# A change to a kernel

A Trainium2 kernel in raw Bass. Each change is traced through the code before it is run; then its result is given, and at the end why.

## The inputs

From the reference program:

~~~python
D_MODEL = 1024
BATCH = 1
SEQ = 1024
DEPTH = 1
DN_HEADS = 4
DN_DK = 128
DN_DV = 128
CONV_K = 4
CHUNK = 64
DSA_HEADS = 8
DSA_DH = 64
Q_RANK = 256
KV_RANK = 128
IDX_HEADS = 8
IDX_DIM = 64
TOPK_MAX = 256
Q_BLOCK = 128
NUM_BUCKETS = 32
MAX_DISTANCE = 128
MEM_LEN = 256
X_HEADS = 4
X_DH = D_MODEL // X_HEADS
D_FF = -(-8 * D_MODEL // (3 * 256)) * 256
EPS = 1e-6
DN_QK_W = DN_HEADS * DN_DK
DN_V_W = DN_HEADS * DN_DV
PROJ_SIZES = (DN_QK_W, DN_QK_W, DN_V_W, DN_V_W, DN_HEADS, DN_HEADS, Q_RANK, KV_RANK, IDX_DIM, IDX_HEADS)
PROJ_OUT = sum(PROJ_SIZES)
MIX_WIDTH = DN_V_W + DSA_HEADS * DSA_DH
DEPTH_2 = 2
D_MIX = D_MODEL
FOX_HEADS = 8
FOX_HEAD_DIM = 64
FOX_W = FOX_HEADS * FOX_HEAD_DIM
MLA_HEADS = 8
MLA_NOPE = 64
MLA_ROPE = 32
MLA_V = 64
MLA_W = MLA_HEADS * MLA_V
Q_LORA = 256
KV_LORA = 128
ROPE_THETA = 10000.0
IN_SIZES = (FOX_W, FOX_W, FOX_W, FOX_HEADS, FOX_W,
            Q_LORA, KV_LORA, MLA_ROPE, MLA_W)
_drawn_inputs = setup_inputs
def setup_inputs(seed=0):
    out = dict(first_inputs(seed))
    for name, value in second_inputs(seed + 1).items():
        if name != "x":
            out[name + "_2"] = value
    return out
def setup_inputs(seed=0):
    import zlib
    import numpy as np
    out = dict(_drawn_inputs(seed))
    spreads = {}
    factors = {'dn_norm_g': 6.552,
     'q_norm_g': 4.763,
     'kv_norm_g': 8.0,
     'kidx_ln_g': 4.658,
     'kidx_ln_b': 5.944,
     'g_xattn': 8.0,
     'g_mem': 8.0,
     'g_ffn': 4.178,
     'g_final': 3.095,
     'norm_g_2': 8.0,
     'b_ada_2': 5.47,
     'q_norm_g_2': 8.0,
     'w_uq_2': 2.744,
     'kv_norm_g_2': 8.0,
     'final_g_2': 2.782}
    for name, (base, spread) in spreads.items():
        noise = np.random.default_rng([zlib.crc32(name.encode()), seed]).standard_normal(out[name].shape)
        drawn = base * np.exp(spread * noise) if base else spread * noise
        out[name] = __import__('jax').numpy.asarray(drawn.astype(out[name].dtype))
    for name, factor in factors.items():
        out[name] = (out[name] * factor).astype(out[name].dtype)
    return out
~~~

## The kernel

This version passes the check below. Parts that the changes do not touch are left out, as marked.

~~~python
from contextlib import ExitStack, contextmanager
import numpy as np
import concourse.bass as bass
from concourse import mybir
F32 = mybir.dt.float32
F32R = mybir.dt.float32r
I32 = mybir.dt.int32
BF16 = mybir.dt.bfloat16
ALU = mybir.AluOpType
ACT = mybir.ActivationFunctionType
AX_X = mybir.AxisListType.X
ds = bass.ds
P = 128
BANK = 512
SEQ = 1024
D = 1024
KD = D // P
NT = SEQ // P
HALVES = SEQ // BANK
EPS = 1e-6
DN_HEADS, DN_DK = 4, 128
DN_W = DN_HEADS * DN_DK
CONV_K = 4
H8, DH = 8, 64
PAIRS = H8 // 2
Q_RANK, KV_RANK = 256, 128
KQ = Q_RANK // P
IDX_DIM = 64
TOPK = 256
NUM_BUCKETS, MAX_DISTANCE = 32, 128
MEM = 256
# ... lines 32 to 37 left out
QK = NOPE + ROPE
# ... lines 39 to 56 left out
TAKEN = -3e38
LEVELS = 7
BAND = 2 * P
HANKEL = BAND + P
# ... lines 61 to 89 left out
def wait(eng, sem, value):
    if not isinstance(value, int) or value > 0:
        eng.wait_ge(sem, value)
# ... lines 93 to 103 left out
    def __init__(self, eng, sem):
        self.eng, self.sem, self.n = eng, sem, 0
# ... lines 106 to 109 left out
class Stage:
    def __init__(self, nc, scope):
        self.nc, self.scope, self.sems = nc, scope, []
    def sb(self, name, shape, dt=F32):
        return self.scope.enter_context(self.nc.sbuf_tensor(self.nc.get_next_instruction_name() + name, shape, dt))
    def ps(self, name, shape):
        return self.scope.enter_context(self.nc.psum_tensor(self.nc.get_next_instruction_name() + name, shape, F32))
    def sem(self, name):
        s = self.scope.enter_context(self.nc.semaphore(self.nc.get_next_instruction_name() + name))
        self.sems.append(s)
        return s
    def two(self, name):
        return [self.sem(f"{name}0"), self.sem(f"{name}1")]
# ... lines 123 to 131 left out
        st = Stage(nc, scope)
# ... lines 133 to 137 left out
    def __init__(self, weights):
        self.w = weights
# ... lines 140 to 144 left out
    def __init__(self, sem):
        self.sem = sem
# ... lines 147 to 149 left out
    def __init__(self, st, nc, kt, dmas, ones, other=None, width=P, ahead=None):
        self.nc, self.kt, self.ones, self.made = nc, kt, ones, ahead is not None
        self.mark = st.sb("w_mark", [P, 2]) if self.made else None
        if other is None:
            self.raw = [st.sb(f"w_raw{s}", [P, kt * width]) for s in range(2)]
            first = 1 if self.made else 0
            self.hi = [st.sb(f"w_hi{s}", [P, kt * width], F32R) for s in range(first, 2)]
            self.lo = [st.sb(f"w_lo{s}", [P, kt * width], F32R) for s in range(first, 2)]
            if self.made:
                self.hi, self.lo = [ahead[0]] + self.hi, [ahead[1]] + self.lo
        else:
            self.raw, self.hi, self.lo = other.raw, other.hi, other.lo
        self.loaded, self.rounded = st.two("w_loaded"), st.two("w_rounded")
        self.ready, self.used = st.two("w_ready"), st.two("w_used")
        self.steps, self.dmas = Slots([1] * len(dmas)), Slots(dmas)
# ... lines 165 to 168 left out
    def load(self, sp, i, b, cols, pieces, kt=None):
# ... lines 170 to 174 left out
        for at, n, src in pieces:
# ... lines 176 to 191 left out
    def multiply(self, pe, i, b, cols, out, hi, lo, kt=None, norm=None):
# ... lines 193 to 212 left out
def tiled(ap, n):
    return ap.unsqueeze(1).to_broadcast([ap.shape[0], n, ap.shape[1]])
def load_stage(nc, const, src, tiles, dst, small, row_sums):
    with stage(nc) as st:
        rows = [st.sb(f"rows{s}", [P, D]) for s in range(2)]
# ... lines 218 to 221 left out
        row_in, turned, copied = st.two("row_in"), st.two("turned"), st.two("copied")
# ... lines 223 to 260 left out
    def __init__(self, st, nc, const, tiles, scale, diag, groups=1, psum=None):
        self.nc, self.const, self.tiles, self.scale, self.groups, self.slots = nc, const, tiles, scale, groups, len(diag)
        self.var, self.root, self.inv, self.fix = (st.sb(f"{n}_tok", [P, groups * tiles]) for n in ("var", "root", "inv", "fix"))
        self.diag = [d[:, 0:tiles * P].rearrange("p (t n) -> p t n", t=tiles) for d in diag]
        self.sums, self.wide = psum or (st.ps("token_sums", [P, groups * tiles])[:, :], [st.ps(f"spread{s}", [P, tiles * P])[:, :] for s in range(self.slots)])
        self.row_sums = None
        self.summed, self.scaled, self.rooted = st.sem("summed"), st.sem("scaled_sums"), st.sem("rooted")
        self.step, self.diag_ready, self.spread = st.sem("root_step"), st.sem("diag_ready"), st.sem("spread")
# ... lines 269 to 271 left out
            last = self.nc.tensor.matmul(self.sums[:, ds(at, 1)], squares[:, t * P:(t + 1) * P], self.const["c_ones"][:, 0:1], start=True, stop=True)
# ... lines 273 to 283 left out
        v, own = self.nc.vector, Own(dve, self.step)
# ... lines 285 to 297 left out
        diag, size = self.diag[g % self.slots].rearrange("p t n -> p (t n)"), self.tiles * P
        for at in range(0, size, BANK):
            part = slice(at, min(at + BANK, size))
            last = self.nc.tensor.matmul(self.wide[g % self.slots][:, part], self.const["c_ones"][:, :], diag[:, part], start=True, stop=True)
        last.then_inc(self.spread, 1)
class Normed:
    def __init__(self, st, nc, const, src, kt, n, gain, hi=None, lo=None, out=None, shift=None, scratch=None, psum=None, ssq=None, on_dve=False, row_sums=None):
        self.on_dve, self.ident = on_dve, const["c_ident"][:, :]
        self.nc, self.src, self.kt, self.gain, self.hi, self.lo, self.out, self.shift = nc, src, kt, gain, hi, lo, out, shift
        scratch = scratch or [st.sb(f"norm_scratch{s}", [P, n])[:, :] for s in range(5)]
        self.sq, self.ssq, self.normed, self.summed = scratch[0:2], scratch[2], scratch[0:4], ssq is not None or row_sums is not None
        if ssq is not None:
            self.ssq = ssq[:, :]
        self.ir = self.make_root(st, nc, const, n // P, 1.0 / (kt * P), [scratch[4]], psum and (psum[0], [psum[1]]))
        self.row_sums = self.ir.row_sums = row_sums
        self.squared, self.added = st.two("squared"), st.sem("added")
        self.scaled, self.rounded, self.split = st.sem("scaled"), st.sem("rounded"), st.two("split")
    def make_root(self, st, nc, const, tiles, scale, diag, psum):
        return InverseRoot(st, nc, const, tiles, scale, diag, psum=psum)
# ... lines 317 to 390 left out
    def __init__(self, st, nc, const, src, kt, n, gain, hi, lo, shift, scratch, ssq, first_gain, ssq_gained):
        super().__init__(st, nc, const, src, kt, n, gain, hi=hi, lo=lo, shift=shift, scratch=scratch, ssq=ssq)
        self.const, self.ssq_gained, self.first_gain, self.second_gain = const, ssq_gained, first_gain, gain
        self.gain = st.sb("gains_of_both", [P, kt])
        self.first_diag = scratch[0].rearrange("p (t n) -> p t n", n=P)
        self.gains_set, self.vars_set, self.first_ready, self.first_spread, self.first_done = (st.sem(n) for n in (
            "gains_set", "vars_set", "first_ready", "first_spread", "first_done"))
    def make_root(self, st, nc, const, tiles, scale, diag, psum):
        return InverseRoot(st, nc, const, tiles, scale, diag, groups=2, psum=psum)
# ... lines 400 to 422 left out
        diag = self.first_diag.rearrange("p t n -> p (t n)")
        for at in range(0, SEQ, BANK):
            last = self.nc.tensor.matmul(self.ir.wide[0][:, at:at + BANK], self.const["c_ones"][:, :], diag[:, at:at + BANK], start=True, stop=True)
# ... lines 426 to 431 left out
def norm_stage(nc, const, norms, ssq_out=None):
# ... lines 433 to 435 left out
        sums = SquareSums(st, nc, norms[0].out, ssq_out) if tiles else None
# ... lines 437 to 474 left out
    def __init__(self, st, nc, x_T, ssq, sq=None):
        self.nc, self.x_T, self.ssq = nc, x_T, ssq
        self.sq = sq or [st.sb(f"sum_sq{s}", [P, SEQ])[:, :] for s in range(2)]
        self.squared, self.added = st.two("sum_squared"), st.sem("sum_added")
# ... lines 479 to 491 left out
        rows = [st.sb(f"rows{s}", [P, D]) for s in range(2)]
# ... lines 493 to 495 left out
        gain_in, turned, scaled, stored = st.sem("gain_in"), st.two("turned"), st.two("scaled"), st.two("stored")
# ... lines 497 to 529 left out
    def __init__(self, st, nc, const, src, gain, hi, lo):
        self.nc, self.const, self.src = nc, const, src
        self.rows = [st.sb(f"m_rows{s}", [P, D]) for s in range(MEM // P)]
        self.m_T = st.sb("m_T", [P, KD, MEM])
        self.tps, sums, wide = st.ps("m_tps", [P, KD, P]), st.ps("m_sums", [P, BANK]), st.ps("m_wide", [P, BANK])
        self.row_in, self.turned, self.copied = st.two("m_row_in"), st.sem("m_turned"), st.sem("m_copied")
        self.norm = Normed(st, nc, const, src=self.m_T, kt=KD, n=MEM, gain=gain, hi=hi, lo=lo, psum=(sums[:, 0:MEM // P], wide[:, 0:MEM]), on_dve=True)
# ... lines 537 to 569 left out
def project_stage(nc, const, w, y_T, hi, lo, x_T, ssq, gate=None, saved=None, ahead=None, memory=None):
# ... lines 571 to 631 left out
class BlockAhead:
    def __init__(self, st, nc, const, w, ahead):
        self.nc, self.ones, self.w, (self.hi, self.lo) = nc, const["c_ones"], w, ahead
        self.raw = st.sb("ahead_raw", [P, KD * P])
        self.loaded, self.rounded = st.sem("ahead_loaded"), st.sem("ahead_rounded")
    def sp(self, sp):
        sp.dma_start(self.raw[:, :].rearrange("p (k n) -> p k n", k=KD), cols_of(self.w, 0, P)).then_inc(self.loaded, 16)
    def pool(self, pool):
        pool.wait_ge(self.loaded, 16)
        PIECE = 2 * P
# ... lines 642 to 686 left out
            nc.gpsimd.tensor_tensor(d_hi[s][:, :], d_raw[s][:, :], const["c_ones"][:, 0:1].to_broadcast([P, D]), ALU.mult).then_inc(d_rounded[s], 1)
# ... lines 688 to 787 left out
                        nc.gpsimd.tensor_tensor(ssq_gained, gained[0], const["c_ones"][:, 0:1].to_broadcast([P, SEQ]), ALU.mult).then_inc(g_added, 1)
# ... lines 789 to 827 left out
    def __init__(self, st, nc, dram, turns_T, spare):
        self.nc, self.dram, self.turns_T = nc, dram, turns_T
        self.pos, self.ang, self.sin = spare
        self.freq, self.sign = st.sb("rope_freq", [P, 1]), st.sb("rope_sign", [P, 1])
        self.table_in, self.step, self.sines = st.sem("rope_in"), st.sem("rope_step"), st.sem("rope_sines")
# ... lines 833 to 844 left out
        own, v, ang, turns, sin = Own(dve, self.step), self.nc.vector, self.ang, self.pos, self.sin
# ... lines 846 to 863 left out
class Modulation:
# ... lines 865 to 867 left out
    def __init__(self, st, nc, dram, mods, raw, c_row):
        self.nc, self.dram, self.raw, self.c_row = nc, dram, raw, c_row
        self.mod, self.norm_gain, self.gain = mods
        self.w = dram["w_ada_2"].rearrange("l n k -> (l n) k")
        self.sums, self.part = st.sb("ada_sums", [P, LAYERS, self.TILES]), st.sb("ada_part", [P, self.SLOTS])
        self.bias = st.sb("ada_bias", [P, LAYERS, self.TILES])
        self.small_in, self.acted, self.gathered, self.biased = (st.sem(f"ada_{n}") for n in ("small_in", "acted", "gathered", "biased"))
        self.loaded, self.summed = ([st.sem(f"ada_{n}{s}") for s in range(self.SLOTS)] for n in ("loaded", "summed"))
# ... lines 876 to 887 left out
    def dve(self, dve, turn, slots):
# ... lines 889 to 895 left out
        if slots[-1] == self.SLOTS - 1:
            for s in range(self.SLOTS):
                dve.wait_ge(self.summed[s], turn + 1)
            sums = self.sums[:, :, :].rearrange("p l n -> p (l n)")
            self.nc.vector.tensor_copy(sums[:, ds(self.SLOTS * turn, self.SLOTS)], self.part[:, :]).then_inc(self.gathered, 1)
    def finish(self, dve):
        own = Own(dve, self.biased)
        dve.wait_ge(self.gathered, self.TURNS)
        own(self.nc.vector.tensor_tensor(self.mod[:, :, :], self.sums[:, :, :], self.bias[:, :, :], ALU.add))
        own(self.nc.vector.scalar_tensor_tensor(out=self.gain[:, :, :], in0=self.mod[:, :, KD:2 * KD], scalar=1.0, in1=self.norm_gain[:, :, :],
                                                op0=ALU.add, op1=ALU.mult))
class Softmax:
    def __init__(self, st, nc, const, heads, widths, dv, probs, probs_T, mask=None, sparse=None, grid=None, order=None, turned=False):
        self.nc, self.const, self.widths, self.dv, self.mask, self.sparse = nc, const, widths, dv, mask, sparse
        self.nt = len(widths)
        self.tiles = order or list(range(self.nt))
        self.n = n = heads * self.nt
        assert n % 4 == 0
        self.S = [st.ps(f"S{s}", [P, HALVES, BANK]) for s in range(2)]
        self.PT = st.ps("PT", [P, HALVES, BANK])
        self.O = st.ps("O", [P, 2, BANK])
        self.probs, self.probs_T = probs, probs_T
        self.neg_max, self.sums, self.inv = st.sb("neg_max", [P, 4]), st.sb("sums", [P, 4]), st.sb("inv", [P, 4])
        self.scores_ready, self.max_ready, self.probs_ready = st.two("scores_ready"), st.two("max_ready"), st.two("probs_ready")
        self.turned, self.summed, self.o_copied = st.two("probs_turned"), st.two("summed"), st.two("o_copied")
        self.copied_lo, self.copied_hi = st.sem("copied_lo"), st.sem("copied_hi")
        self.masked, self.inverted = st.sem("masked"), st.sem("inverted")
        self.scores_read = st.two("scores_read") if sparse or grid else self.probs_ready
        self.grid = grid
        self.ahead = 3 if grid else 2
        self.depth = len(probs)
        self.feature_major = turned
        if turned:
            self.diag, self.diag_ready, self.gated = [st.sb(f"diag{s}", [P, P]) for s in range(2)], st.two("diag_ready"), st.sem("y_gated")
        if grid:
            self.shifted = st.sem("shifted")
            self.on_grid, self.rest, self.factors = st.two("on_grid"), st.two("rest"), st.two("factors")
        self.steps = Slots([1] * n)
        self.wide = [int(self.unit(u)[3] > BANK) for u in range(n)]
# ... lines 935 to 940 left out
        nc, before, after = self.nc, self.steps.before, self.steps.after
# ... lines 942 to 967 left out
                last = nc.tensor.matmul(self.rows_of(head, s, P), self.const["c_ones"][:, 0:self.dv], self.diag[s][:, :], start=True, stop=True)
# ... lines 969 to 978 left out
    def dve(self, dve, i, out, far=None):
        nc, before, after = self.nc, self.steps.before, self.steps.after
        def maximum(u):
# ... lines 982 to 994 left out
            elif self.mask is not None:
                diag = src[:, w - P:w]
# ... lines 997 to 1058 left out
    def act(self, act, i):
        nc, before, after = self.nc, self.steps.before, self.steps.after
        def exponential(u):
# ... lines 1062 to 1071 left out
            nc.scalar.activation(self.probs[u % self.depth][:, 0:w], src[:, 0:w], ACT.Exp, bias=self.neg_max[:, u % 4:u % 4 + 1],
                                 accum_out=self.sums[:, u % 4:u % 4 + 1]).then_inc(self.probs_ready[s], 1)
# ... lines 1074 to 1099 left out
def blocks_stage(nc, const, hi, lo, blocks, save=None, norm=None):
    with stage(nc) as st:
# ... lines 1102 to 1104 left out
        copied, saved = st.two("copied"), st.sem("saved")
# ... lines 1106 to 1143 left out
def gates_stage(nc, const, w, b_f, hi, lo, y_T, scratch, norm, key_rope, turns_T, save, first):
    half, R, R_SWAPPED = ROPE // 2, slice(NOPE, QK), slice(QK, P)
    blocks = [C_FG + i * P for i in range(PAIRS)] + [C_MG + i * P for i in range(PAIRS)]
    with stage(nc) as st:
# ... lines 1148 to 1150 left out
        forget = Forget(st, nc, b_f, const, scratch, acc[0], sw.used[0])
        turned = st.sb("turned_k", [QK, SEQ])
        gated, rotated, saved = st.two("gated"), st.sem("key_rotated"), st.sem("x_saved")
        flat = lambda t: t.rearrange("p h n -> p (h n)")
        with nc.Block() as block:
# ... lines 1156 to 1177 left out
            def _(pe):
                norm.pe(pe, acc[1][:, 0, :])
                for b in range(1 + len(blocks)):
                    if b == 2:
                        pe.wait_ge(forget.softplus, 1)
# ... lines 1183 to 1196 left out
            def _(dve):
# ... lines 1198 to 1201 left out
                v.tensor_tensor(turned[R, :], flat(acc[0][R_SWAPPED, :, :]), turns_T[R_SWAPPED, :], ALU.mult).then_inc(rotated, 1)
# ... lines 1203 to 1205 left out
                v.tensor_tensor(turned[R, :], key_rope[R, :], turned[R, :], ALU.add).then_inc(rotated, 1)
                dve.wait_ge(rotated, 3)
                for at in range(0, P, ROPE):
                    v.tensor_scalar(key_rope[at:at + ROPE, :], turned[R, :], QK ** -0.5, None, ALU.mult)
                forget.dve(dve)
                if first is not None:
                    norm.dve_first(dve)
class Forget:
# ... lines 1214 to 1230 stand in the diff
        act.wait_ge(self.used, 1)
        own(nc.scalar.activation(z[:, :], self.acc[0:H8, :, :].rearrange("p h n -> p (h n)"), ACT.Identity, bias=self.bias[:, :]))
        own(nc.scalar.activation(t[:, :], z[:, :], ACT.Abs))
        own(nc.scalar.activation(t[:, :], t[:, :], ACT.Exp, scale=-1.0))
        own(nc.scalar.activation(t[:, :], t[:, :], ACT.Ln, bias=self.const["c_ones"][0:H8, 0:1]))
    def dve(self, dve):
        own, v, m, cum = Own(dve, self.running), self.nc.vector, self.m, self.cum
        dve.wait_ge(self.softplus, 4)
# ... lines 1239 to 1246 stand in the diff
        self.raw = [st.sb(f"w_raw{s}", [P, kt, P]) for s in range(slots)]
        self.hi = [st.sb(f"w_hi{s}", [P, kt, P], F32R) for s in range(slots)]
        self.lo = [st.sb(f"w_lo{s}", [P, kt, P], F32R) for s in range(slots)]
        self.loaded = [st.sem(f"w_loaded{s}") for s in range(slots)]
        self.rounded, self.ready = st.sem("w_rounded"), st.sem("w_ready")
        self.done, self.out = st.sem("half_done"), st.sem("half_out")
        self.dmas = [sum(pieces[n % slots:n + 1:slots]) for n in range(len(pieces))]
# ... lines 1254 to 1258 left out
    def split(self, pool, n, kt):
# ... lines 1260 to 1263 left out
        self.nc.gpsimd.tensor_tensor(hi, raw, self.ones[:, 0:1].to_broadcast([P, kt * P]), ALU.mult).then_inc(self.rounded, 1)
        pool.wait_ge(self.rounded, n + 1)
        self.nc.gpsimd.tensor_tensor(lo, raw, hi.bitcast(F32), ALU.subtract).then_inc(self.ready, 1)
    def multiply(self, pe, m, kt, out, hi, lo):
        n, h = divmod(m, 2)
        s, part = n % self.slots, slice(h * BANK, (h + 1) * BANK)
        pe.wait_ge(self.ready, n + 1)
        for k in range(kt):
            self.nc.tensor.matmul(out, self.hi[s][:, k, :], hi[:, k, part], start=(k == 0), stop=False)
            self.nc.tensor.matmul(out, self.hi[s][:, k, :], lo[:, k, part], start=False, stop=False)
# ... lines 1274 to 1281 stand in the diff
        self.q, self.k = [x_T[:, s, :] for s in (0, 1)], [x_T[:, s, :] for s in (2, 3)]
        self.v_T, self.v_tok = x_T[:, 4, :], x_T[:, 5, :].rearrange("p (t n) -> p t n", n=P)
        self.probs_T = x_T[:, 6:8, :].rearrange("p a (t n) -> p (a t) n", n=2 * P)
        self.probs = [st.sb(f"probs{s}", [P, 2, SEQ]) for s in range(2)]
        self.neg_max, self.sums, self.inv = (st.sb(n, [P, 2, 2]) for n in ("neg_max", "sums", "inv"))
        self.scores_ready, self.masked, self.max_ready = st.sem("scores_ready"), st.sem("masked"), st.sem("max_ready")
        self.probs_ready, self.inverted, self.scaled = st.sem("probs_ready"), st.sem("inverted"), st.sem("scaled")
        self.turned, self.turned_out = st.sem("probs_turned"), st.sem("turned_out")
        self.o_ready, self.y_ready = st.sem("o_ready"), st.sem("y_ready")
    def scores_of(self, u):
        t = u % NT
        if t < NT // 2:
            return self.S[:, 2 * (t % 2):2 * (t % 2) + 2, :]
        return self.S[:, :, :].rearrange("p (h c) n -> p h (c n)", h=2)
    def groups(self, u):
        return (u % NT) // 2 + 1
    def turns_before(self, u):
        return sum(self.groups(v) for v in range(u)) + 2 * (u // NT + 1)
    def v_turns_before(self, i):
        return sum(self.groups(v) for v in range(i * NT)) + 2 * i
# ... lines 1302 to 1308 stand in the diff
                for h in range(2):
                    last = self.nc.tensor.matmul(out[:, h, a:b], stationary(h, t), moving(h, a, b), start=(n == 0), stop=(n == len(terms) - 1))
        last.then_inc(self.scores_ready, 1)
    def pe_turn(self, pe, u):
        t, before, ident = u % NT, self.turns_before(u), self.const["c_ident"][:, :]
        pe.wait_ge(self.scaled, 2 * (u + 1))
        for g in range(self.groups(u)):
# ... lines 1316 to 1320 left out
            last.then_inc(self.turned, 1)
    def pe_turn_v(self, pe, i):
        before = self.v_turns_before(i)
        for g in range(2):
# ... lines 1325 to 1328 left out
            last.then_inc(self.turned, 1)
    def pe_values(self, pe, u):
# ... lines 1331 to 1334 left out
        for k in range(t + 1):
            if k % 2 == 0:
                pe.wait_ge(self.turned_out, before + k // 2 + 1)
            for h in range(2):
                rows = slice(h * DH, (h + 1) * DH)
# ... lines 1340 to 1342 left out
    def act_turn(self, act, u):
        t, before = u % NT, self.turns_before(u)
        for g in range(self.groups(u)):
            n = min(2, t + 1 - 2 * g)
            act.wait_ge(self.turned, before + g + 1)
            self.nc.scalar.activation(self.probs_T[:, 2 * g:2 * g + n, :], self.PT[(before + g) % 2][:, 0:2 * n * P].rearrange("p (k n) -> p k n", k=n), ACT.Copy)\
                .then_inc(self.turned_out, 1)
    def act_turn_v(self, act, i):
        before = self.v_turns_before(i)
        for g in range(2):
# ... lines 1353 to 1362 stand in the diff
        dve.wait_ge(self.scores_ready, u + 1)
        diag = out[:, :, w - P:w]
        self.nc.vector.tensor_tensor(diag, diag, tiled(self.mask, 2), ALU.add).then_inc(self.masked, 1)
# ... lines 1366 to 1371 stand in the diff
        self.nc.vector.reciprocal(self.inv[:, s, :], self.sums[:, s, :]).then_inc(self.inverted, 1)
        dve.wait_ge(self.inverted, u + 1)
        for h in range(2):
            probs = self.probs[s][:, h, 0:w]
            self.nc.vector.tensor_scalar(probs, probs, self.inv[:, s, h:h + 1], None, ALU.mult).then_inc(self.scaled, 1)
# ... lines 1377 to 1379 left out
def fox_stage(nc, const, w, hi, lo, scratch, y_T, x_T, lat, lat_gain, lat_hi, lat_lo):
    LATENT, V, Q, K = range(4)
    columns, k_at = [], []
    for i in range(PAIRS):
# ... lines 1384 to 1386 left out
        k_at.append(2 * (len(columns) - 1))
    FIRST = 6
    N_HALVES = 2 * len(columns)
    LAST = PAIRS - 1
    filler = lambda i, t: FIRST + NT * i + t
    def filled(i, t):
        if (i, t) == (LAST, 0):
            return N_HALVES - 1
# ... lines 1395 to 1404 stand in the diff
            n, h = divmod(m, 2)
            kind, i, _ = columns[n]
            part = slice(h * BANK, (h + 1) * BANK)
            return lat[:, i, part] if kind == LATENT else {V: ph.v_T, Q: ph.q[i % 2], K: ph.k[i % 2]}[kind][:, part]
        NORM = LAST - 1
        raw = [r[:, :, :].rearrange("p k n -> p (k n)") for r in hb.raw]
        last_of = [max(n for n in range(len(columns)) if n % 2 == s) for s in range(2)]
# ... lines 1412 to 1415 left out
        diag = [d.rearrange("p (t n) -> p t n", n=P) for d in (ph.k[0], ph.q[0])]
# ... lines 1417 to 1424 left out
        def latent_sums(pe):
            pe.wait_ge(l_added, 1)
            pe.wait_ge(l_squared, 3)
            pe.wait_ge(hb.out, N_HALVES - 1)
# ... lines 1429 to 1432 left out
        def latent_spread(pe, n):
            g, h = PARTS[n]
            pe.wait_ge(l_diag, g + 1)
            if n == 0:
                pe.wait_ge(hb.out, N_HALVES)
            else:
                pe.wait_ge(l_scaled, parts_done[n - 1])
            nc.tensor.matmul(ph.half[:, :], const["c_ones"][:, :], diag[g][:, 4 * h:4 * h + 4, :].rearrange("p t n -> p (t n)"), start=True, stop=True).then_inc(l_spread, 1)
        def latent_square(act, k):
            act.wait_ge(hb.out, latents_kept)
            if blocks_split[k] > 0:
                act.wait_ge(hb.ready, blocks_split[k])
# ... lines 1445 to 1448 left out
        def latent_round(act, n):
            g, h = PARTS[n]
            act.wait_ge(l_scaled, parts_done[n])
            for k in tiles_of(g):
                nc.scalar.activation(lat_hi[:, k, cut(h)], lat[:, k, cut(h)], ACT.Copy).then_inc(l_rounded, 1)
# ... lines 1454 to 1456 left out
        def latent_var(dve):
            dve.wait_ge(l_summed, 1)
            for g, depth in ((0, KQ * P), (1, P)):
                part = slice(g * NT, (g + 1) * NT)
                nc.vector.tensor_scalar(l_var[:, part], ph.half[:, part], 1.0 / depth, EPS, ALU.mult, ALU.add).then_inc(l_var_set, 1)
        def latent_invert(dve):
# ... lines 1463 to 1469 left out
            for g in range(2):
                v.tensor_tensor(diag[g], tiled(const["c_ident"][:, :], NT), bcast(l_inv[:, g * NT:(g + 1) * NT], P), ALU.mult).then_inc(l_diag, 1)
# ... lines 1472 to 1477 left out
        def latent_rest(dve, n):
            g, h = PARTS[n]
            dve.wait_ge(l_rounded, parts_done[n])
            for k in tiles_of(g):
# ... lines 1482 to 1499 stand in the diff
                    hb.split(pool, n, KD)
            @block.tensor
            def _(pe):
# ... lines 1503 to 1514 stand in the diff
                    if u > 0:
                        ph.pe_turn(pe, u - 1)
                    m = filled(i, t)
                    if (i, t) == (NORM, NT - 1):
                        latent_sums(pe)
                    if m is not None:
                        pe.wait_ge(hb.out, m)
                        if i == LAST:
# ... lines 1523 to 1530 left out
                ph.pe_turn(pe, PAIRS * NT - 1)
                ph.pe_values(pe, PAIRS * NT - 1)
            @block.scalar
# ... lines 1534 to 1541 stand in the diff
                    i, t = divmod(u, NT)
                    if u > 0:
                        ph.act_turn(act, u - 1)
                    ph.act_exp(act, u)
                    if (i, t) == (LAST, 0):
# ... lines 1547 to 1550 left out
                    if m is not None:
# ... lines 1552 to 1554 left out
                    if i == LAST and 2 <= t < 2 + len(PARTS):
                        latent_round(act, t - 2)
                ph.act_turn(act, PAIRS * NT - 1)
            @block.vector
# ... lines 1559 to 1565 stand in the diff
                    elif (i, t) == (NORM, NT - 1):
                        latent_var(dve)
                    elif (i, t) == (LAST, 0):
                        latent_invert(dve)
                    elif i == LAST:
# ... lines 1571 to 1578 left out
def mla_stage(nc, const, dram, layer, q_hi, q_lo, kv_hi, kv_lo, key_rope, turns_T, y_T, x_T, next_w, ahead):
    BK, BQ, BR, BV = range(4)
    HALVES_OF_PAIR = 8
    scale = QK ** -0.5
# ... lines 1583 to 1586 left out
    with stage(nc) as st:
        hb = HalfBlocks(st, nc, const, KQ, [2, 2, 6, 2] * PAIRS, slots=4)
# ... lines 1589 to 1605 left out
        def half_of(m):
            return ph.S[:, m % 4, :] if m < HALVES_OF_PAIR else ph.half[:, :]
        def terms(i):
            rows = lambda h: slice(h * DH, (h + 1) * DH)
            return [(lambda h, t: ph.q[i % 2][rows(h), t * P:(t + 1) * P], lambda h, a, b: ph.k[i % 2][rows(h), a:b]),
                    (lambda h, t: q_rope[i % 2][rows(h), t * P:(t + 1) * P], lambda h, a, b: key_rope[rows(h), a:b])]
        with nc.Block() as block:
# ... lines 1613 to 1623 left out
            def _(pe):
# ... lines 1625 to 1628 left out
                for m in range(HALVES_OF_PAIR):
                    wait(pe, hb.out, m - 3)
                    project(m)
                for u in range(PAIRS * NT):
                    i, t = divmod(u, NT)
                    if t == 0:
                        pe.wait_ge(hb.out, 8 * i + 8 if i == 0 else 8 * i + 6)
# ... lines 1636 to 1638 left out
                    if i + 1 < PAIRS:
                        pe.wait_ge(hb.out, 8 * (i + 1) + t)
# ... lines 1641 to 1643 left out
                    if t == 0:
                        pe.wait_ge(hb.out, 8 * i + 8)
# ... lines 1646 to 1649 left out
            def _(act):
                def keep(m):
                    i, b, part = m // 8, m // 2 % 4, slice(m % 2 * BANK, (m % 2 + 1) * BANK)
                    if b == BR:
                        return
                    act.wait_ge(hb.done, m + 1)
                    act.wait_ge(hb.out, m)
                    dst = {BK: ph.k[i % 2], BQ: ph.q[i % 2], BV: ph.v_T}[b]
                    nc.scalar.activation(dst[:, part], half_of(m), ACT.Copy, scale=scale if b == BK else 1.0).then_inc(hb.out, 1)
# ... lines 1659 to 1671 left out
            def _(dve):
                def rotate(m):
                    i, b, part = m // 8, m // 2 % 4, slice(m % 2 * BANK, (m % 2 + 1) * BANK)
                    if b != BR:
                        return
                    dve.wait_ge(hb.done, m + 1)
                    dve.wait_ge(hb.out, m)
                    nc.vector.tensor_tensor(q_rope[i % 2][:, part], half_of(m), turns_T[:, part], ALU.mult).then_inc(hb.out, 1)
# ... lines 1680 to 1696 left out
def key_index_stage(nc, const, dram, misc_T, key_T, head_w, db_da, bias_rows):
    with stage(nc) as st:
# ... lines 1699 to 1704 left out
        table, bucket, rows = st.sb("table", [NUM_BUCKETS, H8]), st.sb("bucket", [NUM_BUCKETS, HANKEL]), st.sb("rows", [H8, HANKEL])
        rows_hi, rows_lo = (st.sb(n, [H8, HANKEL], F32R) for n in ("rows_hi", "rows_lo"))
        p_rows = st.ps("p_rows", [P, BANK])
        table_in, looked_up, less, stored = st.sem("table_in"), st.sem("looked_up"), st.sem("less"), st.sem("stored")
        small_in, turned, copied = st.sem("small_in"), st.sem("turned"), st.sem("copied")
# ... lines 1710 to 1772 left out
def index_stage(nc, const, dram, q_hi, q_lo, key_T, head_w, mask, masks, hi, lo, y_T, v_T, gates, spare):
# ... lines 1774 to 1781 left out
    with stage(nc) as st:
# ... lines 1783 to 1795 left out
        running = key_T
        acc = [st.ps(f"proj{s}", [P, HALVES, BANK]) for s in range(2)]
        S = [st.ps(f"S{s}", [P, HALVES, BANK]) for s in range(2)]
        beside = S[1][:, HALVES - 1, BANK - 3 * NS:]
        need, below, flips = beside[:, 0:NS], beside[:, NS:2 * NS], beside[:, 2 * NS:3 * NS].bitcast(I32)
        kept = st.two("kept")
        w_in, w_rounded, w_split, q_used, q_ready = (st.sem(n) for n in ("qw_in", "qw_rounded", "qw_split", "q_used", "q_ready"))
        scores_ready, relu_done, weighed, cleared = (st.sem(n) for n in ("scores_ready", "relu_done", "weighed", "cleared"))
        masked, counted, act_counted, cand_set, step = (st.sem(n) for n in ("masked", "counted", "act_counted", "cand_set", "step"))
# ... lines 1805 to 1808 left out
        with nc.Block() as block:
# ... lines 1810 to 1824 left out
            def _(pe):
# ... lines 1826 to 1836 left out
                for u, (n, t, at, w) in enumerate(units):
# ... lines 1838 to 1841 left out
                    for h in range(2):
                        rows = slice(h * IDX_DIM, (h + 1) * IDX_DIM)
# ... lines 1844 to 1973 left out
def sparse_stage(nc, const, dram, q_hi, q_lo, c_T, c_tok, mask, spare, rows, out):
# ... lines 1975 to 1977 left out
    with stage(nc) as st:
# ... lines 1979 to 1990 left out
        S = [st.ps(f"S{s}", [P, HALVES, BANK]) for s in range(2)]
# ... lines 1992 to 2007 left out
        def groups(u):
            return unit(u)[2] // GROUP + 1
# ... lines 2010 to 2265 left out
def delta_inputs_stage(nc, const, dram, raw, q_T, k_T, v_T, db_da, beta, decay):
    Q, K, V = range(3)
# ... lines 2268 to 2775 left out
def cross_stage(nc, const, w_q, w_kv, hi, lo, m_hi, m_lo, y_T, norm, next_w, ahead):
# ... lines 2777 to 2784 left out
    with stage(nc) as st:
        two = lambda n, shape, dt=F32: [st.sb(f"{n}{s}", shape, dt) for s in range(2)]
        w_raw, w_hi, w_lo = two("w_raw", [P, KD, P]), two("w_hi", [P, KD, P], F32R), two("w_lo", [P, KD, P], F32R)
        k_x, v_x, v_tok = two("k_x", [P, KX, MEM]), st.sb("v_x", [P, KX, MEM]), two("v_tok", [P, NM, X_DH])
        probs, grid = ([st.sb(f"{n}{s}", [P, 2, MEM]) for s in range(3)] for n in ("probs", "grid"))
        probs_T = two("probs_T", [P, NM, WIDE])
        top, neg, sums, inv = (st.sb(n, [P, 2, 2]) for n in ("top", "neg", "sums", "inv"))
        acc = [st.ps(f"acc{s}", [P, BANK]) for s in range(2)]
        S, PT, O, VT = st.ps("S", [P, 2, BANK]), st.ps("PT", [P, NM, WIDE]), st.ps("O", [P, KX, WIDE]), st.ps("VT", [P, BANK])
# ... lines 2794 to 2798 left out
        product, inverted, probs_ready = st.sem("product"), st.sem("inverted"), st.sem("probs_ready")
        turned, copied, o_done, o_out = st.sem("turned"), st.sem("copied"), st.sem("o_done"), st.sem("o_out")
# ... lines 2801 to 2813 left out
        with nc.Block() as block:
# ... lines 2815 to 2913 left out
            def _(act):
# ... lines 2915 to 2938 left out
                def copy_turned(u):
                    act.wait_ge(turned, u + 1)
# ... lines 2941 to 2974 left out
            def _(dve):
                v = nc.vector
                def to_grid_of(u):
                    s, o = u % 3, u % 2
                    src, shift, part = S[:, o, :].rearrange("p (t n) -> p t n", t=2), probs[s][:, :, :], grid[s][:, :, :]
                    dve.wait_ge(scored, u + 1)
                    wait(dve, turned, u - 2)
                    for t in range(2):
                        v.tensor_scalar(shift[:, t, :], src[:, t, :], GRID_ROUND, TAKEN, ALU.add, ALU.max, accum_out=top[:, o, t:t + 1]).then_inc(shifted, 1)
                    dve.wait_ge(shifted, 2 * (u + 1))
                    v.tensor_scalar(part, shift, GRID_ROUND, GRID / 2, ALU.subtract, ALU.add).then_inc(gridded, 1)
# ... lines 2986 to 2988 left out
                def divide(u):
                    s, o = u % 3, u % 2
                    dve.wait_ge(exp_done, u + 1)
                    for t in range(2):
                        v.scalar_tensor_tensor(out=probs[s][:, t, :], in0=probs[s][:, t, :], scalar=1.0, in1=grid[s][:, t, :],
                                               op0=ALU.mult, op1=ALU.mult, accum_out=sums[:, o, t:t + 1]).then_inc(product, 1)
                    dve.wait_ge(product, 2 * (u + 1))
                    v.reciprocal(inv[:, o, :], sums[:, o, :]).then_inc(inverted, 1)
                    dve.wait_ge(inverted, u + 1)
                    for t in range(2):
                        v.tensor_scalar(probs[s][:, t, :], probs[s][:, t, :], inv[:, o, t:t + 1], None, ALU.mult).then_inc(probs_ready, 1)
# ... lines 3000 to 3011 left out
def first_mix(nc, dram, const, gains, x_T, y_T, q_hi, q_lo, row_sums):
    with ExitStack() as ctx:
# ... lines 3014 to 3019 left out
        beta, decay = sb("beta", [P, NT, DN_HEADS]), sb("decay", [P, NT, DN_HEADS])
        flat_x = x_T[:, :, :].rearrange("p k n -> p (k n)")
        at = TILE_AT[NT]
        mask, c_T, c_tok, key_T = (flat_x[:, a:b] for a, b in ((0, at), (at, at + SEQ), (at + SEQ, at + 2 * SEQ), (at + 2 * SEQ, at + 3 * SEQ)))
# ... lines 3024 to 3026 left out
        with nc.sbuf_tensor("h_hi", [P, KD, SEQ], F32R) as hi, nc.sbuf_tensor("h_lo", [P, KD, SEQ], F32R) as lo:
# ... lines 3028 to 3033 left out
            ], save=(saved, x_T[:, :, :]), norm=dict(src=x_T, kt=KD, n=SEQ, gain=gains["g_mix"], row_sums=row_sums,
                                                     scratch=[y_T[:, s, :] for s in range(4)] + [v_T[:, 0, :]]))
            norm_stage(nc, const, [
                dict(src=lat[:, 0:KQ, :], kt=KQ, n=SEQ, gain=gains["q_norm_g"], hi=q_hi, lo=q_lo, scratch=[y_T[:, s, :] for s in range(4)] + [v_T[:, 0, :]]),
                dict(src=lat[:, KQ:KQ + 1, :], kt=1, n=SEQ, gain=gains["kv_norm_g"], out=c_T.unsqueeze(1),
                     scratch=[x_T[:, s, :] for s in (0, 1, 2, 3, KD - 1)])])
# ... lines 3040 to 3048 left out
def first_cross(nc, dram, const, gains, x_T, y_T, m_hi, m_lo, ssq):
    spare_y = [y_T[:, s, :] for s in range(5)]
    with nc.sbuf_tensor("ahead_hi", [P, KD * P], F32R) as ahead_hi, nc.sbuf_tensor("ahead_lo", [P, KD * P], F32R) as ahead_lo:
        ahead = ahead_hi[:, :], ahead_lo[:, :]
        with nc.sbuf_tensor("hx_hi", [P, KD, SEQ], F32R) as hi, nc.sbuf_tensor("hx_lo", [P, KD, SEQ], F32R) as lo:
            cross_stage(nc, const, dram["w_xq"][0], dram["w_xkv"][0], hi, lo, m_hi, m_lo, y_T,
                        dict(src=x_T, kt=KD, n=SEQ, gain=gains["g_xattn"], scratch=spare_y, ssq=ssq), dram["w_xo"][0], ahead)
        with nc.sbuf_tensor("yx_hi", [P, KD, SEQ], F32R) as hi, nc.sbuf_tensor("yx_lo", [P, KD, SEQ], F32R) as lo:
            project_stage(nc, const, dram["w_xo"][0], y_T, hi, lo, x_T, ssq, ahead=ahead)
def first_ffn(nc, dram, const, gains, x_T, y_T, mods, turns_T, ssq, ssq_gained):
    with nc.sbuf_tensor("hf_hi", [P, KD, SEQ], F32R) as hi, nc.sbuf_tensor("hf_lo", [P, KD, SEQ], F32R) as lo:
        ffn_stage(nc, const, dram["w_gate"][0], dram["w_up"][0], dram["w_down"][0], hi, lo, x_T,
                  dict(src=x_T, kt=KD, n=SEQ, gain=gains["g_ffn"], scratch=[y_T[:, s, :] for s in range(5)], ssq=ssq),
# ... lines 3062 to 3068 stand in the diff
            mod, gain, lat_gain = mods[0][:, layer, :], mods[2][:, layer, :], lat_gains[:, layer, :]
            first = dict(first_gain=gains["g_final"], ssq_gained=ssq_gained) if layer == 0 else None
            with nc.sbuf_tensor(f"h2_hi{layer}", [P, KD, SEQ], F32R) as h2_hi:
                lat_hi, lat_lo, ahead = h2_hi[:, 0:KQ + 1, :], h2_hi[:, KQ + 1:2 * (KQ + 1), :], (h2_hi[:, KD - 2, :], h2_hi[:, KD - 1, :])
                with nc.sbuf_tensor(f"lat{layer}", [P, KQ + 3, SEQ], F32) as lat:
                    norm = dict(src=x_T, kt=KD, n=SEQ, gain=gain, shift=mod, scratch=[lat[:, s, :] for s in range(KQ + 3)], ssq=ssq)
                    with nc.sbuf_tensor(f"h2_lo{layer}", [P, KD, SEQ], F32R) as lo:
                        gates_stage(nc, const, w, dram["b_f_2"][layer], h2_hi, lo, y_T, scratch, norm, lat[:, KQ + 2, :], turns_T, (saved, x_T[:, :, :]), first)
# ... lines 3077 to 3099 left out
def columns(a):
# ... lines 3101 to 3121 left out
~~~

## The check

Each version is built for the chip and then run in the instruction-level simulator with its race detector on. The run must end, and the outputs must be finite and agree with the reference within bounds. A version can fail by a data race, a semaphore race, a deadlock, NaN or inf, wrong values, a read of memory that it has not written, or a refusal by the build. The simulator fills memory that was never written with NaN and refuses most reads of bytes that still belong to an earlier tile.

## Change 1, to the kernel above

~~~diff
--- before.py
+++ after.py
@@ -1214,17 +1214,14 @@
     def __init__(self, st, nc, b_f, const, scratch, acc, used):
         self.nc, self.const, self.b_f, self.scratch, self.acc, self.used = nc, const, b_f, scratch, acc, used
         self.z, self.t, self.m, self.cum = (st.sb(n, [H8, SEQ]) for n in ("z", "t", "m", "cum"))
-        self.hi, self.lo = (st.sb(n, [H8, SEQ], F32R) for n in ("cum_hi", "cum_lo"))
         self.bias = st.sb("bias", [H8, 1])
         self.bias_in, self.softplus, self.running, self.stored = st.sem("bias_in"), st.sem("softplus"), st.sem("running"), st.sem("stored")
     def load(self, sp):
         sp.dma_start(self.bias[:, :], self.b_f).then_inc(self.bias_in, 16)
     def store(self, sp):
-        sp.wait_ge(self.running, 4)
-        sp.dma_start(self.scratch[:, 0, :], self.hi[:, :].bitcast(F32)).then_inc(self.stored, 16)
-        sp.wait_ge(self.running, 5)
-        sp.dma_start(self.scratch[:, 1, :], self.lo[:, :].bitcast(F32)).then_inc(self.stored, 16)
-        sp.wait_ge(self.stored, 32)
+        sp.wait_ge(self.running, 3)
+        sp.dma_start(self.scratch, self.cum[:, :]).then_inc(self.stored, 16)
+        sp.wait_ge(self.stored, 16)
     def act(self, act):
         own, nc, z, t = Own(act, self.softplus), self.nc, self.z, self.t
         act.wait_ge(self.bias_in, 16)
@@ -1239,8 +1236,6 @@
         own(v.tensor_scalar(m[:, :], self.z[:, :], 0.0, None, ALU.min))
         own(v.tensor_tensor(m[:, :], m[:, :], self.t[:, :], ALU.subtract))
         own(v.tensor_tensor_scan(cum[:, :], self.const["c_ones"][0:H8, 0:1].to_broadcast([H8, SEQ]), m[:, :], 0.0, ALU.mult, ALU.add))
-        own(v.tensor_scalar(self.hi[:, :], cum[:, :], -1.0, None, ALU.mult))
-        own(v.scalar_tensor_tensor(out=self.lo[:, :], in0=cum[:, :], scalar=-1.0, in1=self.hi[:, :].bitcast(F32), op0=ALU.mult, op1=ALU.subtract))
 class HalfBlocks:
     def __init__(self, st, nc, const, kt, pieces, slots=2):
         self.nc, self.ones, self.slots = nc, const["c_ones"], slots
@@ -1274,8 +1269,8 @@
             last = self.nc.tensor.matmul(out, self.lo[s][:, k, :], hi[:, k, part], start=False, stop=(k == kt - 1))
         last.then_inc(self.done, 1)
 class PairedHeads:
-    def __init__(self, st, nc, const, x_T, mask):
-        self.nc, self.const, self.mask = nc, const, mask
+    def __init__(self, st, nc, const, x_T, mask, decay=None):
+        self.nc, self.const, self.mask, self.decay = nc, const, mask, decay
         self.S = st.ps("S", [P, 2 * HALVES, BANK])
         self.PT = [st.ps(f"PT{s}", [P, BANK]) for s in range(2)]
         self.O, self.half = st.ps("O", [P, BANK]), st.ps("half", [P, BANK])
@@ -1302,7 +1297,8 @@
     def pe_scores(self, pe, u, terms):
         t = u % NT
         w, out = (t + 1) * P, self.scores_of(u)
-        wait(pe, self.probs_ready, 2 * u if t >= NT // 2 or t == 0 else 2 * (u - 1))
+        scores_read = self.probs_ready if self.decay is None else self.max_ready
+        wait(pe, scores_read, 2 * u if t >= NT // 2 or t == 0 else 2 * (u - 1))
         for a in range(0, w, BANK):
             b = min(a + BANK, w)
             for n, (stationary, moving) in enumerate(terms):
@@ -1353,10 +1349,11 @@
             act.wait_ge(self.turned, before + g + 1)
             self.nc.scalar.activation(self.v_tok[:, 4 * g:4 * g + 4, :].rearrange("p t n -> p (t n)"), self.PT[(before + g) % 2][:, :], ACT.Copy).then_inc(self.turned_out, 1)
     def act_exp(self, act, u):
-        w, out, s = (u % NT + 1) * P, self.scores_of(u), u % 2
+        w, s = (u % NT + 1) * P, u % 2
+        src, scale = (self.scores_of(u), 1.0) if self.decay is None else (self.probs[s], -1.0)
         for h in range(2):
             act.wait_ge(self.max_ready, 2 * u + h + 1)
-            self.nc.scalar.activation(self.probs[s][:, h, 0:w], out[:, h, 0:w], ACT.Exp, bias=self.neg_max[:, s, h:h + 1], accum_out=self.sums[:, s, h:h + 1])\
+            self.nc.scalar.activation(self.probs[s][:, h, 0:w], src[:, h, 0:w], ACT.Exp, bias=self.neg_max[:, s, h:h + 1], scale=scale, accum_out=self.sums[:, s, h:h + 1])\
                 .then_inc(self.probs_ready, 1)
     def dve_max(self, dve, u):
         w, out, s = (u % NT + 1) * P, self.scores_of(u), u % 2
@@ -1366,6 +1363,17 @@
         dve.wait_ge(self.masked, u + 1)
         for h in range(2):
             self.nc.vector.tensor_reduce(self.neg_max[:, s, h:h + 1], out[:, h, 0:w], AX_X, ALU.max, negate=True).then_inc(self.max_ready, 1)
+    def dve_decayed_min(self, dve, u):
+        w, out, s = (u % NT + 1) * P, self.scores_of(u), u % 2
+        dve.wait_ge(self.scores_ready, u + 1)
+        diag = out[:, :, w - P:w]
+        self.nc.vector.tensor_tensor(diag, diag, tiled(self.mask, 2), ALU.subtract).then_inc(self.masked, 1)
+        if u > 1:
+            dve.wait_ge(self.turned, self.turns_before(u - 2) + self.groups(u - 2))
+        dve.wait_ge(self.masked, u + 1)
+        for h in range(2):
+            self.nc.vector.tensor_tensor_reduce(out=self.probs[s][:, h, 0:w], in0=out[:, h, 0:w], in1=self.decay[:, h, 0:w], scale=1.0, scalar=-TAKEN,
+                                                op0=ALU.add, op1=ALU.min, accum_out=self.neg_max[:, s, h:h + 1]).then_inc(self.max_ready, 1)
     def dve_scale(self, dve, u):
         w, s = (u % NT + 1) * P, u % 2
         dve.wait_ge(self.probs_ready, 2 * (u + 1))
@@ -1395,10 +1403,10 @@
         return filler(i, t) if i < LAST and filler(i, t) < N_HALVES - 1 else None
     with stage(nc) as st:
         hb = HalfBlocks(st, nc, const, KD, [1] * len(columns))
-        ph = PairedHeads(st, nc, const, x_T, const["c_causal"][:, :])
-        forget = [st.sb(f"forget{s}", [P, SEQ]) for s in range(2)]
-        ones = st.sb("ones_rows", [P, P], F32R)
-        forget_in, ones_set = st.two("forget_in"), st.sem("ones_set")
+        decay, decay_in = st.sb("decay", [P, 2, SEQ]), st.two("decay_in")
+        ph = PairedHeads(st, nc, const, x_T, const["c_causal"][:, :], decay)
+        DECAY_PARTS = (slice(0, 2 * P), slice(2 * P, SEQ))
+        decay_after = {2 * (PAIRS + 1) + PAIRS * i - 1: i + 1 for i in range(LAST)}
         def half_of(m):
             return ph.S[:, m % 4, :] if m < FIRST else ph.half[:, :]
         def kept(m):
@@ -1482,18 +1490,23 @@
                 nc.vector.tensor_tensor(lat_lo[:, k, cut(h)], lat[:, k, cut(h)], lat_hi[:, k, cut(h)].bitcast(F32), ALU.subtract).then_inc(l_split, 1)
         def terms(i):
             rows = lambda h: slice(h * DH, (h + 1) * DH)
-            two = lambda h: slice(h * DH, h * DH + 2)
-            return [(lambda h, t: ph.q[i % 2][rows(h), t * P:(t + 1) * P], lambda h, a, b: ph.k[i % 2][rows(h), a:b]),
-                    (lambda h, t: ones[two(h), :], lambda h, a, b: forget[i % 2][two(h), a:b].bitcast(F32R))]
+            return [(lambda h, t: ph.q[i % 2][rows(h), t * P:(t + 1) * P], lambda h, a, b: ph.k[i % 2][rows(h), a:b])]
         with nc.Block() as block:
             @block.sync
             def _(sp):
+                def load_decay(i):
+                    wait(sp, ph.max_ready, 2 * NT * i)
+                    for n, part in enumerate(DECAY_PARTS):
+                        sp.dma_start(decay[:, :, part], scratch[2 * i:2 * i + 2, part].partition_broadcast(P)).then_inc(decay_in[n], 16)
                 for n, (kind, i, col) in enumerate(columns):
                     hb.load(sp, n, KD, [(0, P, cols_of(w, col, P))])
-                    if kind == Q:
-                        wait(sp, ph.scores_ready, NT * (i - 1))
-                        for h in range(2):
-                            sp.dma_start(forget[i % 2][h * DH:h * DH + 2, :], scratch[2 * i + h]).then_inc(forget_in[i % 2], 16)
+                    if n == 1:
+                        load_decay(0)
+                    if n in decay_after:
+                        load_decay(decay_after[n])
+                for n in range(len(columns), max(decay_after) + 1):
+                    if n in decay_after:
+                        load_decay(decay_after[n])
             @block.gpsimd
             def _(pool):
                 for n in range(len(columns)):
@@ -1503,12 +1516,10 @@
                 for m in range(FIRST):
                     wait(pe, hb.out, m - 3)
                     hb.multiply(pe, m, KD, half_of(m), hi, lo)
-                pe.wait_ge(ones_set, 1)
                 for u in range(PAIRS * NT):
                     i, t = divmod(u, NT)
                     if t == 0:
                         pe.wait_ge(hb.out, FIRST if i == 0 else k_at[i] + 1)
-                        pe.wait_ge(forget_in[i % 2], 32 * (i // 2 + 1))
                     elif t == NT // 2:
                         pe.wait_ge(hb.out, k_at[i] + 2)
                     ph.pe_scores(pe, u, terms(i))
@@ -1534,8 +1545,7 @@
             def _(act):
                 def keep(m):
                     act.wait_ge(hb.done, m + 1)
-                    nc.scalar.activation(kept(m), half_of(m), ACT.Copy, scale=DH ** -0.5 if columns[m // 2][0] == Q else 1.0).then_inc(hb.out, 1)
-                nc.scalar.activation(ones[:, :], const["c_ones"][:, :], ACT.Copy).then_inc(ones_set, 1)
+                    nc.scalar.activation(kept(m), half_of(m), ACT.Copy, scale=-DH ** -0.5 if columns[m // 2][0] == Q else 1.0).then_inc(hb.out, 1)
                 for m in range(FIRST):
                     keep(m)
                 for u in range(PAIRS * NT):
@@ -1559,7 +1569,9 @@
             def _(dve):
                 for u in range(PAIRS * NT):
                     i, t = divmod(u, NT)
-                    ph.dve_max(dve, u)
+                    if t in (0, 2):
+                        dve.wait_ge(decay_in[t // 2], 16 * (i + 1))
+                    ph.dve_decayed_min(dve, u)
                     ph.dve_scale(dve, u)
                     if (i, t) == (NORM, 5):
                         latent_add(dve)
@@ -3062,7 +3074,7 @@
                   dram, mods, y_T, turns_T, gains["g_final"], ssq, ssq_gained)
 def second_block(nc, dram, const, gains, x_T, y_T, mods, lat_gains, turns_T, ssq, ssq_gained):
     with ExitStack() as ctx:
-        scratch = nc.dram_tensor("forget_rows", (H8, 2, SEQ), F32, kind="Internal").ap()
+        scratch = nc.dram_tensor("forget_rows", (H8, SEQ), F32, kind="Internal").ap()
         saved = nc.dram_tensor("saved_x2", (P, KD, SEQ), F32, kind="Internal").ap()
         for layer in range(LAYERS):
             w = dram["w_in_2"][layer]
~~~

### Trace

1. The diff, in order.
 - `Forget`: drops tiles `hi`, `lo` and two DVE ops. `store` sends `cum` after `running` 3 and waits `stored` 16.
 - `PairedHeads.__init__`: new `decay=None`.
 - `pe_scores`: with decay, the wait for PSUM `S` moves from `probs_ready` to `max_ready`.
 - `act_exp`: with decay, reads `probs[s]` in place with `scale=-1.0`.
 - `dve_decayed_min`: new; touches `S`, `mask`, `decay`, `probs`, `neg_max`, `scores_ready`, `masked`, `turned`, `max_ready`.
 - `fox_stage`: `forget`, `ones`, `forget_in`, `ones_set` go; `decay` [P,2,1024] and two `decay_in` come. Also changed are the load order on sync, one matmul term instead of two, Q scaled by `-DH ** -0.5`, and the DVE waits.
 - `second_block`: DRAM `forget_rows` becomes (8,1024).

2. `Forget`. The `own(...)` calls left in `dve` are min, subtract and scan, so `running` reaches 3. The old store waited for 4 (hi) and 5 (lo), which confirms one count per op. `cum` [8,1024] matches `self.scratch` (8,1024). `stored` gets 16 and the wait is for 16, so the row store has landed before the stage ends.

3. Do the signs agree? The old score was s = q·k/8 − cum, from hi+lo = −cum, plus mask. Its bias was −max(s). Now PSUM holds −q·k/8, `ALU.subtract` of the mask makes it −q·k/8 − mask, and `op0=ALU.add` adds `cum`, giving −s. The minimum of −s equals −max(s), which goes to `neg_max`. Exp of (−1)(−s) + (−max s) is exp(s − max s). The Trainium skill (ScalarE: Activation LUTs) gives the form func(scale·in + bias), so the result is the same softmax. Masked entries become large positive, and scale −1 sends them to exp of a very negative number. The starting value `-TAKEN` = 3e38 lies above any visible score, so it does not win the minimum.

4. Operands of `tensor_tensor_reduce`: in0 is PSUM, in1 SBUF `decay`, out SBUF `probs`, accumulator [P,1] in SBUF. The PSUM page allows VectorE one tensor input from PSUM, and there is one. Shapes: in0 [P,w], `decay[:, h, 0:w]` [P,w], out [P,w]. For t ≥ 4 the view spans two banks per head, as the removed reduce also did. The keyword set cannot be checked in the printed lines. It reads consistently as an elementwise result plus a reduction, and a neighbouring `tensor_scalar` also folds with ALU.max through `accum_out`.

5. Does PE overwrite `S` before its reader is through? With decay, the readers of the scores in `S` are only DVE's mask op and the reduce. ACT's exp no longer reads it.
 - u=0: wait value 0 is skipped; `hb.out` ≥ 6 covers ACT's reads of the first six halves.
 - u=1: wait 0; banks 2,3 against 0,1.
 - u=2: `max_ready` ≥ 2, so unit 0 is finished with banks 0,1.
 - u=4: wait 8, all earlier units read.
 - u=8 (t=0): wait 16. u=9: wait 16, and unit 7 covered all four banks.
 - u=31: wait 62.
 Each wait lands on the last reader. While DVE reads unit u−1 for t<4, PE writes the other two banks, so no bank collision arises.

6. Is `probs[s]` free when DVE writes it at u? Old users are DVE's own reduce of u−2, exp(u−2), scale(u−2) and PE's turn(u−2). `dve_scale(u-2)` waited `probs_ready` 2(u−1). The new wait is `turned` ≥ `turns_before(u-2) + groups(u-2)`. At u=2 it is 2+1 = 3: two V turns and turn(0). At u=10, `turns_before(8)` = 20+4 = 24, plus 1 is 25, which is the end of turn(8). `neg_max[s]` is read last by exp(u−2), also covered by `probs_ready`. At u=0 and 1 nothing earlier uses the slot.

7. Does that wait close a cycle? turn(u−2) stands in PE's trip u−1, after scores(u−1). It needs `scaled` of u−2, which DVE issued before trip u. scores(u−1) needs at most `max_ready` 2(u−1), also already given. ACT's `act_turn(u-2)` precedes exp(u−1), so PT is drained without unit u. At the pair boundary, DVE at 8 needs turn(6), in PE trip 7. No cycle.

8. `act_exp` waits `max_ready` 2u+h+1 before reading `probs[s][:, h]`; that increment sits on the op writing the data and the bias. In-place exp then increments `probs_ready`, which DVE waits for fully before scaling. With `decay` None the MLA use keeps src, scale 1.0 and `probs_ready`.

9. Sync order. `filler` is 6+8i+t, and the last fill at (3,0) is N_HALVES−1; with FIRST=6, 15 columns (30 halves) fit: three first, then four per pair. `decay_after` = {9:1, 13:2, 17:3}. Could sync block at `max_ready` 16 with a needed weight behind it? Pair 0 fills halves 6..13, columns 3..6; columns up to 9 are already queued. Pair 1 fills up to 21, column 10, while 13 is queued. `load_decay(3)` follows in the loop over 15..17, after every column. In the other direction, load(9) needs roughly column 5 used, at trip (0,5), before DVE needs decay 1. The exact load wait is left out, and a stricter slot wait (column 7, halves 14,15) would matter: those come at u=8,9, whose PE scores do not need decay 1, but half 15 stands behind turn(8) in trip 9, which does. The separate raw and hi/lo tiles and `hb.ready` point to a raw slot freed by the split, so the printed lines show no such stricter wait.

10. `decay` reuse. `load_decay(i)` waits `max_ready` 16i, so all reads of pair i−1 are done. DVE waits `decay_in[0]` at t=0 for columns 0:256 (w 128, 256), and `decay_in[1]` at t=2 for the rest. Values are 16, 32, 48, 64. Each earlier 16 was waited for before the next load can start, so DMA increments never mix, the hazard the DMA page describes. Source `scratch[2i:2i+2, part]` broadcast is [128,2,256] and [128,2,768], matching dst.

11. Removed waits. `ones_set` and `forget_in` protected only removed tiles. Latent `diag` over `k[0]`, `q[0]` is written in pair 3 after scores of unit 24, when pair 2's reads are complete. The single matmul term has start and stop both at n=0. SBUF changes by 8192 − 8192 − 512 bytes, a drop. Layer 1 stores rows after DVE has waited for all decay loads of layer 0.

12. Nothing fails in the printed lines. The riskiest access is DVE's new write of `probs[s]` against PE's turn of u−2, closed by `dve.wait_ge(self.turned, ...)`. What remains open is the builder's acceptance of the fused reduce and the unprinted load wait. The forecast is a pass.

Verdict before the run: it passes the check (chance of passing: 82 in 100).

### Result

The version passed the check.

## Why change 1 passed

A near version failed with a semaphore race:

~~~text
SemaphoreRace: DVE (I-18628) waits for semaphore $147 I-16329decay_in >= 16, which can be met by SP (I-16370) (incremented it to 16) and also by SP (I-16371) (incremented it to 32): on hardware the wait may pass after either.
~~~

From that version to this one:

~~~diff
--- before.py
+++ after.py
@@ -1404,5 +1404,5 @@
     with stage(nc) as st:
         hb = HalfBlocks(st, nc, const, KD, [1] * len(columns))
-        decay, decay_in = st.sb("decay", [P, 2, SEQ]), st.sem("decay_in")
+        decay, decay_in = st.sb("decay", [P, 2, SEQ]), st.two("decay_in")
         ph = PairedHeads(st, nc, const, x_T, const["c_causal"][:, :], decay)
         DECAY_PARTS = (slice(0, 2 * P), slice(2 * P, SEQ))
@@ -1497,6 +1497,6 @@
                 def load_decay(i):
                     wait(sp, ph.max_ready, 2 * NT * i)
-                    for part in DECAY_PARTS:
-                        sp.dma_start(decay[:, :, part], scratch[2 * i:2 * i + 2, part].partition_broadcast(P)).then_inc(decay_in, 16)
+                    for n, part in enumerate(DECAY_PARTS):
+                        sp.dma_start(decay[:, :, part], scratch[2 * i:2 * i + 2, part].partition_broadcast(P)).then_inc(decay_in[n], 16)
                 for n, (kind, i, col) in enumerate(columns):
                     hb.load(sp, n, KD, [(0, P, cols_of(w, col, P))])
@@ -1571,5 +1571,5 @@
                     i, t = divmod(u, NT)
                     if t in (0, 2):
-                        dve.wait_ge(decay_in, 32 * i + (16 if t == 0 else 32))
+                        dve.wait_ge(decay_in[t // 2], 16 * (i + 1))
                     ph.dve_decayed_min(dve, u)
                     ph.dve_scale(dve, u)
~~~

The easiest place to break is the load of `decay`. `load_decay` issues two DMAs back to back, for `DECAY_PARTS` of 256 and 768 columns, with no wait between them, and DVE wants the first part alone at t = 0.

In this version each part has its own semaphore: `.then_inc(decay_in[n], 16)`, met by `dve.wait_ge(decay_in[t // 2], 16 * (i + 1))`. Only the part-0 DMA of pair i can lift `decay_in[0]` to 16(i + 1). The next pair's load waits at `wait(sp, ph.max_ready, 2 * NT * i)`, and DVE passed both decay waits before raising `max_ready` that far.

The near version put both DMAs on one `decay_in` and waited for `32 * i + (16 if t == 0 else 32)`. Its message names `decay_in >= 16`, met by SP I-16370 (to 16) and by I-16371 (to 32): likely the two parts of pair 0.

The deciding rule is in the message, and the Trainium skill's DMA page agrees. A DMA's 16 increments come from engines that finish independently, so two DMAs in flight on one semaphore can fill a count before either has fully landed. DVE could then read columns 0:256 too early; that effect on a chip is not run.

The trace in hindsight. The forecast was right. Step 10 decided it: `decay_in` is 16, 32, 48, 64 on each semaphore, and each 16 is waited for before the next load. It argued about successive loads and left the separation of the two parts implicit, which is what the near run tests. Recounted: 15 columns and 30 halves; `decay_after` {9: 1, 13: 2, 17: 3}; `turned` 3 at u = 2 and 25 at u = 10; `max_ready` 16 at u = 8 and 9, 62 at u = 31.

Step 9 rested on the left-out wait inside `hb.load`, and step 4 on the builder accepting `tensor_tensor_reduce`. The pass settles both doubts for this check; neither is run on a chip.

To carry over. When a load is split into several DMAs in flight together and the consumer waits for one part first, check that each part waited for alone has its own semaphore, and that the next load on that semaphore starts only after the consumer's earlier wait has passed, or after the increments that this wait counts have all arrived.
